# Two-layer hybrid trunk: gated recurrence, attention and a squared-ReLU MLP

A Trainium2 kernel in Tile, and a series of changes to it. Each change is traced through the code, then its result is given.

`trunk` runs `L = 2` layers over 1024 features and 1024 tokens, with the tokens held as two halves of `W = 512` columns. Each call of `op` records work for PE, ACT, DVE or SP, and `Op` derives `preds` from the `writers` and `readers` lists of the `Buf` or `Part` objects that it names. After everything is recorded, `prog.order()` fixes the issue order, a tile is made when its first user comes up, and `o.emit(o.on)` issues the instructions; the framework adds semaphores from the accesses in that order. Products with the weights run on F32R high and low parts, three matmuls for each 128 rows of the contraction, accumulating in PSUM. The MLP uses a two-by-two block scheme with seven products, named "11", "21", "22" and "t1" to "t4", whose hidden values pass through DRAM buffers from the `up` functions to `down`.

## The inputs

The reference program's inputs, by name, type and shape:

~~~text
x: float32 [1, 1024, 1024]
norm_mix: float32 [2, 1024]
w_in: float32 [2, 1024, 3584]
attn_out_gain: float32 [2, 512]
hgrn_lb_logits: float32 [2, 512]
hgrn_out_gain: float32 [2, 128]
w_out: float32 [2, 1024, 1024]
norm_mlp: float32 [2, 1024]
w_up: float32 [2, 1024, 4096]
w_down: float32 [2, 4096, 1024]
norm_final: float32 [1024]
~~~

## The kernel

This version passes the check below. Parts that the changes do not touch are left out, as marked.

~~~python
import heapq
import itertools
from contextlib import ExitStack
import numpy as np
import concourse.bass as bass
import concourse.tile as tile
from concourse import mybir
from concourse._compat import with_exitstack
F32 = mybir.dt.float32
F32R = mybir.dt.float32r
U32 = mybir.dt.uint32
AF = mybir.ActivationFunctionType
OP = mybir.AluOpType
D = 1024
S = 1024
L = 2
AH = 8
HH = 4
EPS = 1e-6
NEG = -1e30
KT = D // 128
NH = 2
W = 512
Q = 256
G_IN, G_OUT, G_UP, G_DN = 14, 4, 16, 16
G_LAYER = G_IN + G_OUT + G_UP + G_DN
SIDE = (0, 1)
LEVELS = (1, 2, 4, 8, 16, 32, 64)
MASKED = 5
EARLY = 10
COUNT = {"kk": 3, "slot": 71, "raw": 4, "trig": 2, "whi": 8, "wlo": 8, "ls": 4, "last": 2, "row": 2, "rc": 4, "z": 2, "gemm": 3, "sc": 2, "tr": 2, "acc": 1,
         "dram": 1 << 20, "const": 1 << 20}
LOOKAHEAD = {"PE": 60e3, "SP": 36e3}
PATIENCE = 5e3
RELEASE = {"PE": 200.0, "ACT": 190.0, "DVE": 190.0, "SP": 900.0}
TABLES = {"ln": "natural_log_exp_and_others", "sig": "sigmoid_and_others"}
def weave(*parts):
    live = [[0, *p] if isinstance(p, tuple) else [0, p, 1] for p in parts]
    while live:
        part = min(live, key=lambda p: p[0] / p[2])
        part[0] += 1
        if next(part[1], live) is live:
            live.remove(part)
class Buf:
    def __init__(self, name, tag, shape, dt, width=None):
        self.name, self.tag, self.shape, self.dt, self.width = name, tag, shape, dt, width
        self.tile, self.writers, self.readers, self.left = None, [], [], 0
        self.first, self.last, self.taken = None, None, False
    def __getitem__(self, key):
        return self.tile[key]
    @property
    def t(self):
        return self.tile if self.width is None else self.tile[:, :self.width]
class Part:
    def __init__(self, buf, start, stop):
        self.buf, self.start, self.stop = buf, start, stop
        self.writers, self.readers = [], []
    @property
    def t(self):
        return self.buf.tile[:, self.start:self.stop]
    def __getitem__(self, key):
        return self.t[key]
class Op:
    def __init__(self, index, engines, writes, reads, emit, table, join):
        self.index, self.engines, self.emit, self.table = index, engines, emit, table
        base = [getattr(b, "buf", b) for b in writes + reads]
        self.bufs = list(dict.fromkeys(base))
        self.preds, self.succs, self.writes, self.fresh = set(), [], list(dict.fromkeys(base[:len(writes)])), []
        self.ready, self.start, self.on = 0.0, None, None
        for b in reads:
            self.preds.update(b.writers)
            b.readers.append(self)
        for b in self.writes:
            if b.first is None:
                b.first = index
        for b in writes:
            self.preds.update(b.readers)
            if join:
                b.writers = b.writers + [self]
            else:
                self.preds.update(b.writers)
                b.writers, b.readers = [self], []
        self.preds.discard(self)
        for b in self.bufs:
# ... lines 85 to 89 left out
class Program:
    LATENCY = {"PE": 210.0, "ACT": 190.0, "DVE": 190.0, "SP": 1800.0}
    TABLE = 1280.0
    def __init__(self):
        self.ops = []
    def op(self, eng, cost, writes, reads, emit, table=None, join=False):
        engines = eng if isinstance(eng, dict) else {eng: cost}
        self.ops.append(Op(len(self.ops), engines, list(writes), list(reads), emit, table, join))
    def order(self):
# ... lines 99 to 122 left out
        for o in self.ops:
            if not o.waiting:
                arrive(o)
        now, done, out = 0.0, 0, []
        while done < len(self.ops):
# ... lines 128 to 187 left out
            if kind == "end":
# ... lines 189 to 194 left out
                for s in o.succs:
                    lag = 0.0 if s.engines.keys() == {o.on} and o.on != "SP" else self.LATENCY[o.on]
                    s.ready = max(s.ready, now + lag)
                    s.waiting -= 1
                    if not s.waiting:
                        seq += 1
                        heapq.heappush(events, (max(now, s.ready), seq, "ready", s))
# ... lines 202 to 209 left out
def trunk(ctx: ExitStack, tc: tile.TileContext, xT, wts, cols, trig, toep, lmask, ident_d, out):
    nc = tc.nc
    V, A, PE = nc.vector, nc.scalar, nc.tensor
    ctx.enter_context(tc.manual_schedule())
    const = ctx.enter_context(tc.tile_pool(name="const", bufs=1))
    sbuf = ctx.enter_context(tc.tile_pool(name="sbuf", bufs=1))
    psum = ctx.enter_context(tc.tile_pool(name="psum", bufs=1, space=bass.MemoryType.PSUM))
    dram = ctx.enter_context(tc.tile_pool(name="dram", bufs=1, space=bass.MemoryType.DRAM))
    pools = {t: sbuf for t in COUNT}
    pools.update({t: psum for t in ("gemm", "sc", "tr", "acc")}, dram=dram, const=const)
    C_MIX, C_MLP, C_FIN, C_ATT, C_HG, C_LB = 0, 16, 32, 40, 48, 50
# ... lines 221 to 235 left out
    def col(i):
        return colt[:, i:i + 1]
    def slot(name, dt=F32, shape=None, width=None):
        return Buf(name, "slot", shape or [128, W], dt, width)
    def bank(name, tag, width=None):
        return Buf(name, tag, [128, W], F32, width)
    def c_mm(n):
        return max(107.0, 2.3 + n / 2.4)
    def c_act(n):
        return 80.0 + 0.833 * n
    def c_tt(n):
        return 65.0 + 1.042 * n
    def c_ts(n):
        return 65.0 + 0.521 * n
    def tt(dst, a, b, kind, n=W, extra=()):
        op("DVE", c_tt(n), [dst[0]], [x[0] for x in (a, b) if x[0] is not None] + list(extra),
           lambda e: V.tensor_tensor(dst[1](), a[1](), b[1](), op=kind))
    def whole(b):
        return b, lambda: b.t
    def act(dst, src, func, n=W, bias=None, scale=1.0, table=None):
        op("ACT", c_act(n), [dst], [src] + ([bias] if bias else []),
           lambda e: A.activation(dst.t, src.t, func, bias=bias.t if bias else 0.0, scale=scale), table)
# ... lines 258 to 261 left out
    def scaled(hi, lo, src, scale, by, n=W, join=False):
        op("ACT", c_act(n), [hi[0]], [src[0], by], lambda e: A.activation(hi[1](), src[1](), AF.Copy, scale=scale()), join=join)
        op("DVE", c_tt(n) + 60, [lo[0]], [src[0], hi[0], by],
           lambda e: V.scalar_tensor_tensor(lo[1](), src[1](), scale(), hi[1]().bitcast(F32), op0=OP.mult, op1=OP.subtract),
           join=join)
    def hilo(src, name, pair=False):
        if pair:
            both = Buf(name, "kk", [128, 2 * W], F32R)
            hi, lo = Part(both, 0, W), Part(both, W, 2 * W)
        else:
            hi, lo = slot(name + "h", F32R), slot(name + "l", F32R)
        split(whole(hi), whole(lo), whole(src))
        return hi, lo
    def load(dst, view, src, nbytes, src_buf=None, join=False):
        op("SP", max(650.0, nbytes / 360.0), [dst], [src_buf] if src_buf else [], lambda e: nc.sync.dma_start(view(), src()), join=join)
    class Group:
        def __init__(self, g, name):
            self.g, self.name, self.pieces, self.halves = g, name, {}, {}
        def raw(self, i):
            h, j = divmod(i, 2)
            if h not in self.halves:
                raw = self.halves[h] = Buf(self.name, "raw", [128, 1024], F32)
                load(raw, lambda: raw.t, lambda: wts[self.g][:, h * 1024:(h + 1) * 1024], 1 << 19)
            raw = self.halves[h]
            return raw, lambda: raw[:, j * 512:(j + 1) * 512]
        def piece(self, i):
            if i not in self.pieces:
                self.pieces[i] = parts(self.raw(i), f"{self.name}{i}")
            return self.pieces[i]
    def parts(src, name):
        hi, lo = Buf(name + "h", "whi", [128, 512], F32R), Buf(name + "l", "wlo", [128, 512], F32R)
        split(whole(hi), whole(lo), src, 512)
        return hi, lo
    def gemm(ps, pieces, xs, ts=slice(0, W)):
        n = len(xs)
        for k0 in range(0, n, 2):
            (wh, wl), xx = pieces[k0 // 4], xs[k0:k0 + 2]
            def emit(e, k0=k0, wh=wh, wl=wl, xx=xx):
                for j in range(2):
                    k = k0 + j
                    cs = slice(k % 4 * 128, k % 4 * 128 + 128)
                    xh, xl = xx[j]
                    PE.matmul(ps.t, lhsT=wh[:, cs], rhs=xh[:, ts], start=k == 0, stop=False)
                    PE.matmul(ps.t, lhsT=wh[:, cs], rhs=xl[:, ts], start=False, stop=False)
                    PE.matmul(ps.t, lhsT=wl[:, cs], rhs=xh[:, ts], start=False, stop=k == n - 1)
            op("PE", 6 * c_mm(ts.stop - ts.start), [ps], [wh, wl] + [b for x in xx for b in x], emit)
    def gemm8(ps, grp, m, hf, acts):
        gemm(ps, [grp.piece(2 * m), grp.piece(2 * m + 1)], [x[hf] for x in acts])
    def gemm4(ps, grps, m, hf, acts, ts=slice(0, W)):
        gemm(ps, [grps[m // 4].piece(m % 4)], [x[hf] for x in acts], ts)
    def gemm_tok(ps, grp, acts, blk, j):
        hf, c = divmod(blk, 4)
        ts = slice(c * 128, (c + 1) * 128)
        for k0 in range(0, KT, 2):
            wh, wl = grp.piece(k0 // 2)
            xs = [acts[k][hf] for k in range(k0, k0 + 2)]
            def emit(e, k0=k0, xs=xs, wh=wh, wl=wl):
                o = ps[:, j * 256:(j + 1) * 256]
                for i in range(2):
                    cs = slice(i * 256, (i + 1) * 256)
                    xh, xl = xs[i][0][:, ts], xs[i][1][:, ts]
                    PE.matmul(o, lhsT=xh, rhs=wh[:, cs], start=k0 + i == 0, stop=False)
                    PE.matmul(o, lhsT=xl, rhs=wh[:, cs], start=False, stop=False)
                    PE.matmul(o, lhsT=xh, rhs=wl[:, cs], start=False, stop=k0 + i == KT - 1)
            op("PE", 6 * c_mm(256), [ps], [wh, wl] + [b for x in xs for b in x], emit)
    class Squares:
        def __init__(self, name, width=None):
            self.name, self.width, self.acc = name, width, None
        def add(self, x):
            sq, n = slot(self.name + "sq", width=self.width), self.width or W
            act(sq, x, AF.Square, n)
# ... lines 333 to 340 left out
                def emit(e):
                    PE.matmul(ps.t, lhsT=ones_r.t, rhs=ah.t, start=True, stop=False)
                    PE.matmul(ps.t, lhsT=ones_r.t, rhs=al.t, start=False, stop=True)
# ... lines 344 to 357 left out
    def stt(dst, a, scalar, b, n=W, by=colt, op1=OP.mult):
        op("DVE", c_tt(n) + 60, [dst[0]], [a[0], b[0]] + ([by] if callable(scalar) else []),
           lambda e: V.scalar_tensor_tensor(dst[1](), a[1](), scalar() if callable(scalar) else scalar, b[1](),
                                            op0=OP.mult, op1=op1))
    def norm_in(l, xs, hf, hs, rs, xsaved):
        if l:
            for k in range(KT):
                d, x = Buf(f"xd{k}_{hf}", "dram", [128, W], F32), xs[k][hf]
                load(d, lambda d=d: d.t, lambda x=x: x.t, 1 << 18, x)
                xsaved[k][hf] = d
        for k in range(KT):
            x, hi, lo = xs[k][hf], slot(f"n{l}{k}_{hf}h", F32R), slot(f"n{l}{k}_{hf}l", F32R)
            def gain(c=C_MIX + l * KT + k):
                return col(c)
            scaled(whole(hi), whole(lo), whole(x), gain, colt)
            hs[k][hf] = hi, lo
            yield
        r = rstd([xs[k][hf] for k in (4, 5, 6, 7, 0, 1, 2, 3)], D, f"n{l}{hf}", True)
        pt, rc = bank("rc", "tr"), Buf("rc", "rc", [128, 4], F32)
        def emit(e):
            for c in range(4):
                PE.transpose(pt[:, c:c + 1], r[0:1, c * 128:(c + 1) * 128], ident[0:1, 0:1])
        op("PE", 4 * 109.0, [pt], [r, ident], emit)
        op("ACT", 90.0, [rc], [pt], lambda e: A.copy(rc.t, pt[:, 0:4]))
        rs[hf] = r, rc
        yield
    def norm_out(xs, t0, width=W):
        r = rstd(xs[4:] + xs[:4], D, "fin", width=width)
        yield
        if width == Q:
            pairs = []
            for k in range(0, KT, 2):
                y = slot("y", shape=[128, 2, Q])
                for i in range(2):
                    op("ACT", c_act(Q) + 110, [y], [xs[k + i], colt], lambda e, y=y, i=i, k=k + i: A.activation(
                        y[:, i], xs[k].t, AF.Copy, scale=col(C_FIN + k)), join=True)
                pairs.append(y)
            for k, y in zip(range(0, KT, 2), pairs):
                tt(whole(y), whole(y), (r, lambda: r.t[:, None, :].to_broadcast([128, 2, Q])), OP.mult)
                op("SP", 730.0, [], [y], lambda e, k=k, y=y: nc.sync.dma_start(
                    out[k * 128:(k + 2) * 128, t0:t0 + Q].rearrange("(i p) t -> p i t", i=2), y.t))
                yield
            return
        for k in (4, 5, 6, 7, 0, 1, 2, 3):
            y = slot("y", width=width)
            stt(whole(y), whole(xs[k]), lambda k=k: col(C_FIN + k), whole(r), width)
            op("SP", 730.0, [], [y],
               lambda e, k=k, y=y: nc.sync.dma_start(out[k * 128:(k + 1) * 128, t0:t0 + width], y.t))
            yield
    def table():
        return [[None] * NH for _ in range(KT)]
    def rows(k, hf):
        return slice(k * 128, (k + 1) * 128), slice(hf * W, (hf + 1) * W)
    def load_x(src, k, hf):
        x = slot(f"x{k}_{hf}")
        i, j = rows(k, hf)
        saved = src and src[k][hf]
        if saved:
            load(x, lambda: x.t, lambda: saved.t, 1 << 18, saved)
        else:
            load(x, lambda: x.t, lambda: xT[i, j], 1 << 18)
        return x
    def fill(dst, value):
# ... lines 421 to 425 left out
    def emit(e):
        for _ in range(11):
            PE.matmul(warm[:, 0:128], lhsT=ones.t, rhs=ones.t, start=True, stop=True)
# ... lines 429 to 460 left out
    for l in range(L):
# ... lines 462 to 500 left out
                        def emit(e, v=v, ps=ps, j=j, c=cc * 2 + j, rc=rc):
                            src = ps[:, j * 256:(j + 1) * 256].rearrange("p (m d) -> p m d", m=2)
                            if e == "DVE":
                                V.tensor_scalar(v[:, j], src, rc[:, c:c + 1], None, op0=OP.mult)
                            else:
                                A.activation(v[:, j], src, AF.Copy, scale=rc[:, c:c + 1])
# ... lines 507 to 522 left out
            def emit(e):
                for c in range(n):
                    cs = slice(c * 128, (c + 1) * 128)
                    if transpose:
                        PE.transpose(dst[:, cs], a(c, cs), ident.t)
                    else:
                        PE.matmul(dst[:, cs], lhsT=a(c, cs), rhs=b(c, cs), start=True, stop=True)
            op("PE", n * (109.0 if transpose else 218.0), [dst], reads + [ident] * transpose, emit)
        def hgrn_rec(p, pr):
            for m in range(2):
                h = 2 * p + m
                last = None
                for hf in range(NH):
# ... lines 536 to 547 left out
                        def emit(e, pa=pa, z=z, k=k, g=g):
                            for c in range(2):
                                PE.matmul(pa[:, c * 192:c * 192 + 192], lhsT=k[:, (2 * g + c) * 128:(2 * g + c + 1) * 128],
                                          rhs=z[:, 2 * g + c, :], start=True, stop=True)
# ... lines 552 to 561 left out
                    for i, b in enumerate(LEVELS):
# ... lines 563 to 569 left out
                            def emit(e, pa=pa, k=k, q=q, b=b, by_half=by_half):
                                for c in range(4):
                                    PE.matmul(pa[0:128 - b, c * 64:c * 64 + 64], lhsT=k[:, c * 128:c * 128 + 128 - b],
                                              rhs=by_half(q)[:, c, :, 1, :], start=True, stop=True)
# ... lines 574 to 580 left out
                        else:
                            def emit(e, pa=pa, k=k, q=q, b=b):
                                for j in range(0, W, 2 * b):
                                    r = j % 128
                                    PE.matmul(pa[r:r + b, j // 2:j // 2 + b], lhsT=k[:, j:j + b], rhs=q[:, j + b:j + 2 * b],
                                              start=True, stop=True)
                            op("PE", 4 * 109.0, [pa], [k, q], emit)
                            for r in range(0, 128, 2 * b):
# ... lines 589 to 595 left out
                                op({"DVE": c_tt(4 * b), "ACT": c_act(4 * b)}, 0, [at], [pa, at], keep)
                        def half(x, s, b=b):
                            return lambda: x.t.rearrange("p (n s b) -> p n s b", s=2, b=b)[:, :, s, :]
                        def part(s, b=b, nb=nb, tv=tv):
                            return lambda: tv().rearrange("p (n s) -> p n s", s=2)[:, :, s:s + 1].to_broadcast([128, nb, b])
# ... lines 601 to 622 left out
                    for c in range(nc_):
# ... lines 624 to 627 left out
                        def emit(e, dst=dst, src=src, c=c, pkv=pkv, tots=tots, decay=decay):
                            kv = pkv[:, c * 128:(c + 1) * 128]
                            if src is None:
                                V.tensor_copy(dst(), kv)
                            else:
                                V.scalar_tensor_tensor(dst(), src(), tots[:, decay + c:decay + c + 1], kv,
                                                       op0=OP.mult, op1=OP.add)
                        op("DVE", 260.0, [db], [pkv, tots] + ([sb] if sb else []), emit)
                    po = bank("po", "acc")
                    def emit(e, po=po, v=v, at=at, st=st, start_=start_, q=q):
                        for c in range(4):
                            cs = slice(c * 128, (c + 1) * 128)
                            sc = st[:, cs] if c else start_ and start_.t
                            PE.matmul(po[:, cs], lhsT=v(c), rhs=at[:, cs], start=True, stop=sc is None)
                            if sc is not None:
                                PE.matmul(po[:, cs], lhsT=sc, rhs=q[:, cs], start=False, stop=True)
                    op("PE", 8 * 218.0, [po], v2 + [at, st, q] + ([start_] if start_ else []), emit)
                    r = rstd([po], 128, "ho", True)
                    t = slot("ho")
                    stt(whole(t), whole(po), lambda l=l: col(C_HG + l), whole(r))
                    tt(whole(t), whole(t), whole(gt), OP.mult)
                    keep_ = []
                    for y in hilo(t, "mh"):
                        d = Buf(f"mh{l}_{h}_{hf}_{len(keep_)}", "dram", [128, W], F32)
                        load(d, lambda d=d: d.t, lambda y=y: y.t.bitcast(F32), 1 << 18, y)
                        keep_.append(d)
                    hout[h][hf] = keep_
                    yield
        def attn_proj(u):
            grp = [Group(g0 + 8 + 3 * u + j, f"w{l}a{u}{j}") for j in range(3)]
            q4[u] = Buf(f"q4{l}{u}", "dram", [2, 32, 2, 4, W], F32)
            for hf in range(NH):
                trg = []
                for i in range(2):
                    t = Buf("trig", "trig", [128, W], F32)
                    load(t, lambda t=t: t.t, lambda i=i, hf=hf: trig[i][:, hf * W:(hf + 1) * W], 1 << 18)
                    tt(whole(t), whole(t), whole(rs[hf][0]), OP.mult)
                    trg.append(t)
                cs_, sn_ = trg
                for j in range(2):
                    pa = bank("psa", "gemm")
                    gemm8(pa, grp[j], 0, hf, hs)
                    pb = bank("psb", "gemm")
                    gemm8(pb, grp[j], 1, hf, hs)
                    t1, t2, t3, t4 = slot("t1"), slot("t2"), slot("t3"), slot("t4")
                    tt(whole(t1), whole(pa), whole(cs_), OP.mult)
                    tt(whole(t3), whole(pa), whole(sn_), OP.mult)
                    tt(whole(t2), whole(pb), whole(sn_), OP.mult)
                    tt(whole(t4), whole(pb), whole(cs_), OP.mult)
                    tt(whole(t1), whole(t1), whole(t2), OP.subtract)
                    tt(whole(t3), whole(t3), whole(t4), OP.add)
                    if j == 0:
                        qk_st[0, u, hf] = Buf(f"q{l}{u}{hf}", "dram", [2, 32, 2, 4, W], F32)
                    elif hf == 0:
                        qk_st[1, u] = [Buf(f"k{part}{l}{u}", "dram", [32, 2, 4, S], F32) for part in "hl"]
                    for o, t in ((0, t1), (1, t3)):
                        th, tl = hilo(t, "rt")
                        for part, y in enumerate((th, tl)):
                            if j == 0:
                                d = qk_st[0, u, hf]
                                load(d, lambda d=d, o=o, part=part: d[part, :, o], lambda y=y: y.t.bitcast(F32), 1 << 18, y, True)
                            else:
                                d = qk_st[1, u][part]
                                load(d, lambda d=d, o=o, hf=hf: d[:, o, :, hf * W:(hf + 1) * W], lambda y=y: y.t.bitcast(F32),
                                     1 << 18, y, True)
                        if j == 0 and hf == 1:
                            for part, y in enumerate((th, tl)):
                                z = slot("rp", F32R)
                                op("ACT", c_act(W), [z], [y], lambda e, z=z, y=y: A.copy(
                                    z.t.rearrange("p (r a) -> p r a", r=4), y.t.bitcast(F32).rearrange("p (a r) -> p r a", r=4)))
                                load(q4[u], lambda d=q4[u], o=o, part=part: d[part, :, o], lambda z=z: z.t.bitcast(F32),
                                     1 << 18, z, True)
                    yield
                    yield
            for b2 in range(4):
                ps = bank("psva", "gemm")
                for j in range(2):
                    gemm_tok(ps, grp[2], hs, b2 * 2 + j, j)
                for j in range(2):
# ... lines 707 to 715 left out
                    d, o = vd[u, b2 // 2], (b2 % 2 * 2 + j) * 128
                    load(d, lambda d=d, o=o: d[o:o + 128, :], lambda t=t: t.t.rearrange("p h d -> p (h d)").bitcast(F32),
                         1 << 18, t, True)
                yield
# ... lines 720 to 729 left out
            def __init__(self, h):
                self.u, self.hq, self.tiles = *divmod(h, 4), {}
# ... lines 732 to 748 left out
        def blocks(hd, n):
            for x in (n % 2 * 2, n % 2 * 2 + 1):
                if n < 2:
                    yield hd.q(0), 128 * x, slice(0, 128 * x + 128), 384 - 128 * x
                elif n < 4:
                    yield hd.q(1), 128 * x, slice(384 + 128 * x, 640 + 128 * x), 512
                else:
                    yield hd.q4(), 128 * x, slice(x, S, 4), 768
        class Stats:
            def __init__(self):
                self.buf, self.parts = Buf("ls", "ls", [128, 32], F32), {}
            def part(self, i):
                return self.parts.setdefault(i, Part(self.buf, i, i + 1))
            def all(self, cs):
                return [p for i, p in self.parts.items() if cs.start <= i < cs.stop]
        def scores(hd, n, st, at):
            sp, t, ps = [], None, None
            k2 = [hd.k(part) for part in range(2)]
            for i, (q, q0, keys, x0) in enumerate(blocks(hd, n)):
                w = len(range(*keys.indices(S)))
                if t is None or o + w > W:
                    t, ps, o = slot("sp"), bank("sc", "sc"), 0
                def emit(e, ps=ps, q=q, q0=q0, keys=keys, o=o, w=w):
                    for part, k in enumerate(k2):
                        PE.matmul(ps[:, o:o + w], lhsT=q[:, q0:q0 + 128], rhs=k[:, keys], start=part == 0, stop=part == 1)
                op("PE", 2 * c_mm(w), [ps], [q] + k2, emit, join=o > 0)
                def emit(e, ps=ps, t=t, o=o, w=w, m=st.part(at + i), x0=x0):
                    V.tensor_tensor_reduce(t[:, o:o + w], ps[:, o:o + w], tpt[:, x0:x0 + w], -0.125, 3e38,
                                           OP.add, OP.min, m.t)
                op("DVE", c_tt(w), [t, st.part(at + i)], [ps, tpt], emit, join=True)
                sp.append((t, o, w))
                o += w
            return sp
        def soft(sp, st, at):
            for i, (t, o, w) in enumerate(sp):
                m, sum_ = st.part(at + i), st.part(at + 8 + i)
                op("ACT", c_act(w) + 190, [t, sum_], [t, m], lambda e, t=t, o=o, w=w, m=m, sum_=sum_: A.activation(
                    t[:, o:o + w], t[:, o:o + w], AF.Exp, bias=m.t, scale=-1.0, accum_out=sum_.t), "ln", True)
        def rows_of(st, cs):
            n = cs.stop - cs.start
            pt = bank("lt", "tr")
            op("PE", 109.0, [pt], [*st.all(cs), ident], lambda e: PE.transpose(pt[0:n, 0:128], st.buf[:, cs], ident.t))
            row = Buf("lrow", "row", [32, 128], F32)
            op("ACT", c_act(128), [row], [pt], lambda e: A.copy(row[0:n, :], pt[0:n, 0:128]))
            d = Buf(f"l{next(serial)}", "dram", [n, 128], F32)
            load(d, lambda: d.t, lambda: row[0:n, :], 512 * n, row)
            return d
        def spread(d, s, name):
            rb = slot(name)
            for i in range(2):
                load(rb, lambda i=i: rb[64 * i:64 * i + 64, :],
                     lambda i=i: d[8 * s + 4 * i:8 * s + 4 * i + 4, :].rearrange("a b -> (a b)")[None].to_broadcast([64, W]),
                     1 << 17, d, True)
            return rb
        def divide(st, ar):
            cs = slice(8, 16)
            op("DVE", 110.0, st.all(cs), st.all(cs), lambda e: V.reciprocal(st.buf[:, cs], st.buf[:, cs]))
            rb = spread(rows_of(st, cs), 0, "rb")
            tt(whole(ar), whole(ar), whole(rb), OP.mult)
        def merge(st, ar, ar4):
            d = rows_of(st, slice(0, 32))
            ml, w = slot("ml", shape=[128, 4, 128]), slot("mw", shape=[128, 4, 128])
# ... lines 811 to 819 left out
            def v(s):
                return w, lambda: w[0:8, s, :].rearrange("p (a r) -> p a r", r=4)
            def both(x, s, step=1):
                return x[0:8, s:s + step + 1:step, :]
            tt(v(0), local(0), far(2), OP.min, 128)
# ... lines 825 to 843 left out
                    def part(i, x=x):
                        return x, lambda: x.t.rearrange("p (r h a) -> p r h a", r=2, h=2)[:, :, i, :]
# ... lines 846 to 852 left out
            def emit(e):
                for i, (t, o, _) in enumerate(sp):
                    for c in range(2):
                        PE.transpose(pt[:, i * 256 + c * 128:i * 256 + c * 128 + 128], t[:, o + c * 128:o + c * 128 + 128], ident.t)
# ... lines 857 to 859 left out
                def part(h, pp=pp):
                    return pp, lambda: pp.t.rearrange("p (c h a) -> p c h a", c=2, h=2)[:, :, h]
                split(part(0), part(1), (pt, lambda i=i: pt[:, i * 256:i * 256 + 256].rearrange("p (c a) -> p c a", c=2)), 256)
                vs = strided_values(u, x + i)
                def emit(e, pp=pp, vs=vs, i=i):
                    for c, v in enumerate(vs):
                        PE.matmul(po[:, i * 256:i * 256 + 256], lhsT=v[:, hq, :], rhs=pp[:, c * 256:c * 256 + 256],
                                  start=c == 0, stop=c == 1)
# ... lines 868 to 888 left out
                def emit(e, pt=pt, trs=trs):
                    for at, (i, kb) in enumerate(trs):
                        t, o, w = sp[i]
                        PE.transpose(pt[:, at * 128:at * 128 + 128], t[:, o + kb * 128:o + kb * 128 + 128], ident.t)
# ... lines 893 to 896 left out
                def emit(e, ph=ph, pl=pl, prods=prods, bi=bi):
                    at = 0
                    for vi, (v, c, w) in enumerate(prods):
                        first = (vi % 2 if n > 3 else vi + bi) == 0
                        final = vi % 2 == 1 if n > 3 else vi == len(prods) - 1 and bi == len(todo) - 1
                        for p in ph, pl:
                            PE.matmul(po[:, c:c + w], lhsT=v[:, hq, :], rhs=p[:, at:at + w], start=first and p is ph,
                                      stop=final and p is pl)
                        at += w
# ... lines 906 to 983 left out
        bo = {n: [] for n in ("11", "21", "22", "t1", "t2", "t3", "t4")}
        hf32, xmid = table(), table()
        def norm_up(hf):
            for k in range(KT):
                d, x = Buf(f"xm{l}_{k}_{hf}", "dram", [128, W], F32), xs[k][hf]
                load(d, lambda d=d: d.t, lambda x=x: x.t, 1 << 18, x)
                xmid[k][hf] = d
            r = rstd([xs[k][hf] for k in range(KT)], D, f"m{l}", True)
            yield
            for p in range(4):
                for k in (p, p + 4):
                    t = hf32[k][hf] = slot("mt")
                    stt(whole(t), whole(xs[k][hf]), lambda c=C_MLP + l * KT + k: col(c), whole(r))
                if hf == 0:
                    bo["11"].append(hilo(hf32[p][0], "b11", p < COUNT["kk"]))
                    bo["21"].append(hilo(hf32[p + 4][0], "b21"))
                else:
                    (b11, b12), (b21, b22) = hf32[p], hf32[p + 4]
                    bo["22"].append(hilo(b22, "b22"))
                    t3 = slot("t3")
                    tt(whole(t3), whole(b22), whole(b12), OP.subtract)
                    bo["t3"].append(hilo(t3, "bt3"))
                    tt(whole(b12), whole(b12), whole(b11), OP.subtract)
                    bo["t1"].append(hilo(b12, "bt1"))
                    tt(whole(b22), whole(b22), whole(b12), OP.subtract)
                    bo["t2"].append(hilo(b22, "bt2"))
                    tt(whole(b21), whole(b21), whole(b22), OP.subtract)
                    bo["t4"].append(hilo(b21, "bt4"))
                yield
        ao = {n: [None] * 16 for n in ("11", "21", "22", "t1", "t2", "t3", "t4")}
        def spill(n, j, t):
            d = ao[n][j] = Buf(f"a{l}{n}_{j}", "dram", [128, W], F32)
            load(d, lambda: d.t, lambda: t.t, 1 << 18, t)
        def relu2(t, src=None):
            def emit(e):
                A.activation(t.t, (src or t).t, AF.Relu)
                A.activation(t.t, t.t, AF.Square)
            op("ACT", 2 * c_act(W) + 170, [t], [src or t], emit)
        def group_up(j):
            return Group(g0 + G_IN + G_OUT + j, f"w{l}u{j}")
        def add_product(ps, piece, b, first=True):
            wh, wl = piece
            for k0 in range(0, 4, 2):
                xx = bo[b][k0:k0 + 2]
                def emit(e, k0=k0, xx=xx):
                    for k, (xh, xl) in enumerate(xx, k0):
                        cs = slice(k * 128, k * 128 + 128)
                        PE.matmul(ps.t, lhsT=wh[:, cs], rhs=xh.t, start=first and k == 0, stop=False, skip_group_check=True)
                        PE.matmul(ps.t, lhsT=wh[:, cs], rhs=xl.t, start=False, stop=False, skip_group_check=True)
                        PE.matmul(ps.t, lhsT=wl[:, cs], rhs=xh.t, start=False, stop=k == 3, skip_group_check=True)
                op("PE", 6 * c_mm(W), [ps], [wh, wl] + [b_ for x in xx for b_ in x], emit)
        def product(piece, b, tag):
            ps = bank("psu", tag)
            add_product(ps, piece, b)
            return ps
        def sums_of(grp):
# ... lines 1040 to 1048 left out
            yield parts(whole(s4), "s4")
        def operands(j, c11, c12, c21, c22):
            t2, t3, t4 = slot("t2"), slot("t3"), slot("t4")
            tt(whole(t3), whole(c22), whole(c12), OP.subtract)
            spill("t3", j, t3)
            tt(whole(c12), whole(c12), whole(c11), OP.subtract)
            spill("t1", j, c12)
            tt(whole(t2), whole(c22), whole(c12), OP.subtract)
            spill("t2", j, t2)
            tt(whole(t4), whole(c21), whole(t2), OP.subtract)
            spill("t4", j, t4)
        m1s = {}
        def up_early():
            for j in range(EARLY):
                grp = group_up(j)
                m1, c11 = slot("m1"), slot("c11")
                act(m1, product(grp.piece(0), "11", "sc"), AF.Copy)
                m1s[j] = m1
                tt(whole(c11), whole(m1), whole(product(grp.piece(1), "21", "gemm")), OP.add)
                relu2(c11)
                spill("11", j, c11)
                yield
        def up_rest(j):
            grp, m1, c11 = group_up(j), m1s[j], slot("c11")
            load(c11, lambda: c11.t, lambda d=ao["11"][j]: d.t, 1 << 18, ao["11"][j])
            sums = sums_of(grp)
            u2, u3, c12, c22 = (slot(n) for n in ("u2", "u3", "c12", "c22"))
            tt(whole(u2), whole(m1), whole(product(next(sums), "t2", "tr")), OP.add)
            s1 = next(sums)
            tt(whole(u3), whole(u2), whole(product(next(sums), "t3", "gemm")), OP.add)
            p = product(s1, "t1", "sc")
            tt(whole(c22), whole(u3), whole(p), OP.add)
            relu2(c22)
            spill("22", j, c22)
            add_product(p, next(sums), "22", False)
            tt(whole(c12), whole(u2), whole(p), OP.add)
            relu2(c12)
            tt(whole(u3), whole(u3), whole(product(grp.piece(3), "t4", "tr")), OP.add)
            relu2(u3)
            spill("21", j, u3)
            operands(j, c11, c12, u3, c22)
        def up_all(j):
# ... lines 1091 to 1094 left out
            act(m1, chain, AF.Copy)
            tt(whole(c11), whole(m1), whole(product(grp.piece(1), "21", "sc")), OP.add)
            relu2(c11)
            spill("11", j, c11)
            add_product(chain, next(sums), "t2", False)
            act(u2, chain, AF.Copy)
            p = product(next(sums), "t1", "tr")
            add_product(chain, next(sums), "t3", False)
            act(u3, chain, AF.Copy)
            tt(whole(c22), whole(u3), whole(p), OP.add)
            relu2(c22)
            spill("22", j, c22)
            add_product(chain, grp.piece(3), "t4", False)
            relu2(c21, chain)
            spill("21", j, c21)
            add_product(p, next(sums), "22", False)
            tt(whole(c12), whole(u2), whole(p), OP.add)
            relu2(c12)
            operands(j, c11, c12, c21, c22)
        weave((out_part(0, xs, (1,)), 8), (norm_up(0), 5))
        weave(up_early())
        weave(norm_up(1))
        for j in range(16):
            if j < EARLY:
                up_rest(j)
            else:
                up_all(j)
        xs = table()
        g = g0 + G_IN + G_OUT + G_UP
        sums = [slot("s") for _ in range(16)]
        def raw(j, c, n, name):
            t = Buf(f"w{l}d{name}{j}", "raw", [128, 512 * n], F32)
            load(t, lambda: t.t, lambda at=g + j: wts[at][:, 512 * c:512 * (c + n)], n << 18)
            return [(t, lambda i=i: t[:, 512 * i:512 * i + 512]) for i in range(n)]
        def w_s1(j):
            a21, a22 = raw(j, 2, 2, "b")
            tt(whole(sums[j]), a21, a22, OP.add)
            return whole(sums[j])
        def w_11(j):
            a11, = raw(j, 1, 1, "a")
            tt(whole(sums[j]), whole(sums[j]), a11, OP.subtract)
            return a11
        def w_s3(j):
            a11, a21 = raw(j, 1, 2, "c")
            t = slot("s3")
            tt(whole(t), a11, a21, OP.subtract)
            return whole(t)
        def w_s4(j):
            a12, = raw(j, 0, 1, "d")
            tt(whole(sums[j]), a12, whole(sums[j]), OP.subtract)
            return whole(sums[j])
        def down(n, weight, banks, into, first=True, tail=0):
            def operands(j):
                t = slot("al")
                load(t, lambda t=t: t.t, lambda d=ao[n][j]: d.t, 1 << 18, ao[n][j])
                return *hilo(t, "a"), *parts(weight(j), f"w{l}d{n}{j}")
            def step(j, q, th, tl, wh, wl):
                ps = banks[q]
                def emit(e, cs=slice(q * 128, q * 128 + 128)):
                    PE.matmul(ps.t, lhsT=wh[:, cs], rhs=th.t, start=first and j == 0, stop=False, skip_group_check=True)
                    PE.matmul(ps.t, lhsT=wh[:, cs], rhs=tl.t, start=False, stop=False, skip_group_check=True)
                    PE.matmul(ps.t, lhsT=wl[:, cs], rhs=th.t, start=False, stop=j == 15, skip_group_check=True)
                op("PE", 3 * c_mm(W), [ps], [wh, wl, th, tl], emit)
                if j < 15:
                    return
                for half, hf in into:
                    m = 4 * half + q
                    if xs[m][hf] is None:
                        xs[m][hf] = load_x(xmid, m, hf)
                    tt(whole(xs[m][hf]), whole(xs[m][hf]), whole(ps), OP.add)
            together = 16 - tail
            for j in range(together):
                have = operands(j)
                for q in range(4):
                    step(j, q, *have)
                yield
            have = [operands(j) for j in range(together, 16)]
            for q in range(4) if tail else ():
                for j in range(together, 16):
                    step(j, q, *have[j - together])
                yield
        def banks(*tags):
            return [bank("psd", t) for t in tags]
        some, rest = ("gemm", "gemm", "gemm", "acc"), ("sc", "sc", "tr", "tr")
        weave(down("t1", w_s1, banks(*rest), ((1, 1), (0, 1))))
        chain = banks(*some)
        weave(down("11", w_11, chain, ((0, 0),)))
        weave(down("t2", lambda j: whole(sums[j]), chain, ((0, 1),), False))
        weave(down("t3", w_s3, chain, ((1, 1),), False))
        weave(down("t4", lambda j: raw(j, 3, 1, "e")[0], chain, ((1, 0),), False))
        weave(down("21", lambda j: raw(j, 0, 1, "f")[0], banks(*rest), ((0, 0),)))
        final = down("22", w_s4, banks(*some), ((0, 1),), tail=4)
        if l + 1 < L:
            hs, rs, xsaved = table(), {}, table()
            after = [norm_in(l + 1, xs, hf, hs, rs, xsaved) for hf in range(NH)]
            weave((final, 16), (after[0], 9))
            weave(after[1])
            continue
        weave((final, 16), (norm_out([x[0] for x in xs], 0), 9))
        weave(norm_out([x[1] for x in xs], W))
    loaded = "ln"
    for o in prog.order():
        for b in o.fresh:
            single = b.tag in ("dram", "const")
            b.tile = pools[b.tag].tile(b.shape, b.dt, name=b.name, tag=b.name if single else b.tag,
                                       bufs=1 if single else COUNT[b.tag])
        if o.on == "ACT" and o.table and o.table != loaded:
            loaded = o.table
            A.preload_act_table_set(TABLES[o.table])
        o.emit(o.on)
def _constants():
    half = 32
    inv = (np.float32(10000.0) ** (-np.arange(half, dtype=np.float32) / np.float32(half))).astype(np.float32)
    ang = np.arange(S, dtype=np.float32)[:, None] * inv[None, :]
    trig = np.stack([np.repeat(np.cos(ang).T, 4, axis=0), np.repeat(np.sin(ang).T, 4, axis=0)]).astype(np.float32)
# ... lines 1210 to 1217 left out
    lm = np.zeros((128, MASKED, 64), np.float32)
    for n, b in enumerate(LEVELS[:MASKED]):
        odd = i[(i // b) % 2 == 1]
        lm[:, n, :] = (j // (2 * b) == odd // (2 * b)) & ((j // b) % 2 == 0)
# ... lines 1222 to 1262 left out
def kernel(**inputs):
# ... lines 1264 to 1270 left out
    for name, v in (("x", xT), ("wts", wts), ("cols", cols), ("trig", trig), ("toep", toep), ("lm", lm),
                    ("eye", eye)):
        arrays[f"in_{name}_dram"] = v
        args.append(nc.dram_tensor(f"in_{name}_dram", v.shape, mybir.dt.from_np(v.dtype), kind="ExternalInput").ap())
    args.append(nc.dram_tensor("out_0_dram", (D, S), F32, kind="ExternalOutput").ap())
# ... lines 1276 to 1280 left out
~~~

## The check

Each version is built for the chip and then run in the instruction-level simulator with its race detector on. The run must end, and the outputs must be finite and agree with the reference within bounds. A version can fail by a data race (a PSUM bank conflict among them), a semaphore race, a deadlock, NaN or inf, wrong values, a read of memory that it has not written, or a refusal by the build. The simulator fills memory that was never written with NaN and refuses most reads of bytes that still belong to an earlier tile. Tile gives a tile its slot at its first write; tiles of one tag take their slots in the order in which the code first writes them, while other ready work may be reordered; a deadlock over slots is found when the kernel is built.

## Change 1, to the kernel above

~~~diff
--- before.py
+++ after.py
@@ -398,7 +398,7 @@
                     out[k * 128:(k + 2) * 128, t0:t0 + Q].rearrange("(i p) t -> p i t", i=2), y.t))
                 yield
             return
-        for k in (4, 5, 6, 7, 0, 1, 2, 3):
+        for k in range(KT):
             y = slot("y", width=width)
             stt(whole(y), whole(xs[k]), lambda k=k: col(C_FIN + k), whole(r), width)
             op("SP", 730.0, [], [y],
@@ -1007,7 +1007,7 @@
                     bo["t1"].append(hilo(b12, "bt1"))
                     tt(whole(b22), whole(b22), whole(b12), OP.subtract)
                     bo["t2"].append(hilo(b22, "bt2"))
-                    tt(whole(b21), whole(b21), whole(b22), OP.subtract)
+                    tt(whole(b21), whole(b22), whole(b21), OP.subtract)
                     bo["t4"].append(hilo(b21, "bt4"))
                 yield
         ao = {n: [None] * 16 for n in ("11", "21", "22", "t1", "t2", "t3", "t4")}
~~~

The change makes `norm_out` write its full-width output tiles in order of `k` from 0, and swaps the operands of the subtraction in `norm_up` that forms `b21` for `bt4`. Two things are to be checked: whether the sign of `bt4` matches the sign with which `up_rest` and `up_all` add its product, and whether each `y` in `norm_out` reaches the rows of `out` belonging to its `k`.

`norm_up` at `hf == 1` turns `b22` into t2 and stores its split in `bo["t2"]`. The swapped line then leaves t2 − b21 in `b21`, where the kernel above leaves b21 − t2. `up_rest` uses the stored split in `tt(whole(u3), whole(u3), whole(product(grp.piece(3), "t4", "tr")), OP.add)`, and `up_all` uses it in `add_product(chain, grp.piece(3), "t4", False)`, which accumulates in PSUM. Both add, and `u3`, `chain` and `piece(3)` are untouched.

The sum ahead of `relu2` therefore loses piece(3)·(b21 − t2) where it should gain it. It is off by twice that product for all 16 `j`. The values leave through `spill("21", ...)` and, by way of `operands`, `spill("t4", ...)`. `down("21", ...)` and `down("t4", ...)` add them into `xs[m][0]` for all eight `m`.

In `norm_out`, `k` takes each of 0 to 7 once. `xs[k]`, `col(C_FIN + k)` and `out[k * 128:(k + 1) * 128, t0:t0 + width]` share it, so every `y` reaches its own rows. The first 512 tokens leave the MLP with wrong values.

Verdict: it gives wrong values.

Result: the version gave wrong values.

~~~text
output 0 (1, 1024, 1024): relative error 8.931e-01 (under 2e-2 is asked for); farthest at (0, 2, 177): 50.741111755371094 for -113.72947692871094
~~~

## Change 2, to the kernel above

~~~diff
--- before.py
+++ after.py
@@ -688,8 +688,9 @@
                                 load(d, lambda d=d, o=o, part=part: d[part, :, o], lambda y=y: y.t.bitcast(F32), 1 << 18, y, True)
                             else:
                                 d = qk_st[1, u][part]
-                                load(d, lambda d=d, o=o, hf=hf: d[:, o, :, hf * W:(hf + 1) * W], lambda y=y: y.t.bitcast(F32),
-                                     1 << 18, y, True)
+                                load(d, lambda d=d, o=o, hf=hf: d.t.rearrange("i o h (r a) -> i o h r a", r=4)[
+                                    :, o, :, :, hf * 128:hf * 128 + 128], lambda y=y: y.t.bitcast(F32).rearrange(
+                                        "p (r a) -> p r a", r=4), 1 << 18, y, True)
                         if j == 0 and hf == 1:
                             for part, y in enumerate((th, tl)):
                                 z = slot("rp", F32R)
~~~

The change makes `attn_proj` store each half of the keys to `qk_st[1, u]` as four runs of 128 columns, placed 256 columns apart. Two things are to be checked: whether the store's source and destination patterns pair the same elements and together fill the buffer, and whether each column that `scores` reads through `k[:, keys]` holds the token that `keys` and the bias at `x0` assume.

The source view `"p (r a) -> p r a"` cuts the 512 columns of `y` into four runs of 128, so run r, position a is token 512·hf + 128·r + a. The destination puts it at column 256·r + 128·hf + a. Both sides walk 128 rows, 4 runs and 128 positions in one order. Half 0 fills the lower 128 of every 256 columns and half 1 the upper, so the store is consistent and all 1024 columns are written.

The code that fills `k` and `scores` itself are unchanged, and the kernel above stores token t at column t. Now columns 128–255 hold tokens 512–639 and columns 256–383 hold tokens 128–255. `blocks` still counts `keys` in tokens. At n = 0, x = 1 the queries are 128–255 and `keys` is `slice(0, 256)`, with the bias at `x0` = 256.

Those queries meet tokens 512–639, which lie in their future, under the bias meant for their own block. The values in `vd` stay in token order through `d[o:o + 128, :]`, so the weights of the six displaced 128-column blocks also multiply other tokens' values. The attention output is wrong.

Verdict: it gives wrong values.

Result: the version gave wrong values.

~~~text
output 0 (1, 1024, 1024): relative error 7.332e-01 (under 2e-2 is asked for); farthest at (0, 833, 470): 57.83399963378906 for -54.71462631225586
~~~

## Change 3, to the kernel above

~~~diff
--- before.py
+++ after.py
@@ -1143,35 +1143,25 @@
             a12, = raw(j, 0, 1, "d")
             tt(whole(sums[j]), a12, whole(sums[j]), OP.subtract)
             return whole(sums[j])
-        def down(n, weight, banks, into, first=True, tail=0):
-            def operands(j):
+        def down(n, weight, banks, into, first=True):
+            for j in range(16):
                 t = slot("al")
                 load(t, lambda t=t: t.t, lambda d=ao[n][j]: d.t, 1 << 18, ao[n][j])
-                return *hilo(t, "a"), *parts(weight(j), f"w{l}d{n}{j}")
-            def step(j, q, th, tl, wh, wl):
-                ps = banks[q]
-                def emit(e, cs=slice(q * 128, q * 128 + 128)):
-                    PE.matmul(ps.t, lhsT=wh[:, cs], rhs=th.t, start=first and j == 0, stop=False, skip_group_check=True)
-                    PE.matmul(ps.t, lhsT=wh[:, cs], rhs=tl.t, start=False, stop=False, skip_group_check=True)
-                    PE.matmul(ps.t, lhsT=wl[:, cs], rhs=th.t, start=False, stop=j == 15, skip_group_check=True)
-                op("PE", 3 * c_mm(W), [ps], [wh, wl, th, tl], emit)
-                if j < 15:
-                    return
-                for half, hf in into:
-                    m = 4 * half + q
-                    if xs[m][hf] is None:
-                        xs[m][hf] = load_x(xmid, m, hf)
-                    tt(whole(xs[m][hf]), whole(xs[m][hf]), whole(ps), OP.add)
-            together = 16 - tail
-            for j in range(together):
-                have = operands(j)
-                for q in range(4):
-                    step(j, q, *have)
-                yield
-            have = [operands(j) for j in range(together, 16)]
-            for q in range(4) if tail else ():
-                for j in range(together, 16):
-                    step(j, q, *have[j - together])
+                th, tl = hilo(t, "a")
+                wh, wl = parts(weight(j), f"w{l}d{n}{j}")
+                for q, ps in enumerate(banks):
+                    def emit(e, ps=ps, cs=slice(q * 128, q * 128 + 128), wh=wh, wl=wl, th=th, tl=tl, j=j):
+                        PE.matmul(ps.t, lhsT=wh[:, cs], rhs=th.t, start=first and j == 0, stop=False, skip_group_check=True)
+                        PE.matmul(ps.t, lhsT=wh[:, cs], rhs=tl.t, start=False, stop=False, skip_group_check=True)
+                        PE.matmul(ps.t, lhsT=wl[:, cs], rhs=th.t, start=False, stop=j == 15, skip_group_check=True)
+                    op("PE", 3 * c_mm(W), [ps], [wh, wl, th, tl], emit)
+                    if j < 15:
+                        continue
+                    for half, hf in into:
+                        m = 4 * half + q
+                        if xs[m][hf] is None:
+                            xs[m][hf] = load_x(xmid, m, hf)
+                        tt(whole(xs[m][hf]), whole(xs[m][hf]), whole(ps), OP.add)
                 yield
         def banks(*tags):
             return [bank("psd", t) for t in tags]
@@ -1183,7 +1173,7 @@
         weave(down("t3", w_s3, chain, ((1, 1),), False))
         weave(down("t4", lambda j: raw(j, 3, 1, "e")[0], chain, ((1, 0),), False))
         weave(down("21", lambda j: raw(j, 0, 1, "f")[0], banks(*rest), ((0, 0),)))
-        final = down("22", w_s4, banks(*some), ((0, 1),), tail=4)
+        final = down("22", w_s4, banks(*some), ((0, 1),))
         if l + 1 < L:
             hs, rs, xsaved = table(), {}, table()
             after = [norm_in(l + 1, xs, hf, hs, rs, xsaved) for hf in range(NH)]
~~~

The change folds `operands` and `step` of `down` into one loop over `j` and the banks, and drops the `tail` grouping of the last four `j` in `final`. Two things are to be checked: whether each `emit`, run later, uses the `ps`, weights and operands of its own `j` and `q`, and whether the slots and banks taken while `final` is woven with its partner can all be released.

`emit` takes `ps=ps`, `cs`, `wh=wh, wl=wl, th=th, tl=tl, j=j` as defaults when it is defined, and the load binds `t=t` and `d=ao[n][j]`. `first` is one value for each call of `down`. The 16 × 4 emits run later, from `prog.order()`, and each keeps its own set. Every op lists its `ps` as written, so `preds` chains j = 0 to 15 on each bank. `start` is true only at j = 0, and the additions into `xs` read `ps` after j = 15.

The six other calls set no `tail` and ran all 16 `j` in this order already. `final` still yields 16 times, now once for each `j`, where it was 12 + 4. Each `j` takes three slots, one `raw`, one `whi` and one `wlo`, last read by ops of that same `j`; the tail held four operand sets together, so demand falls.

The four banks are three `gemm` and one `acc`. Their release needs only the 64 matmul ops of `final` and its additions to `xs[m][1]`. The partner works on `xs[k][0]` and makes nothing that `final` reads. The 16 `xs` tiles, at most 16 `sums`, at most 16 split tiles of the partner and three for a `j` make 51 of 71 slots, which leaves 20 for the tiles of `rstd`, so no wait closes a circle.

Verdict: it passes the check.

Result: the version passed the check.

## Change 4, to the kernel above

This one passes the check and is taken as given; a later change starts from it.

~~~diff
--- before.py
+++ after.py
@@ -1148,14 +1148,20 @@
                 t = slot("al")
                 load(t, lambda t=t: t.t, lambda d=ao[n][j]: d.t, 1 << 18, ao[n][j])
                 return *hilo(t, "a"), *parts(weight(j), f"w{l}d{n}{j}")
-            def step(j, q, th, tl, wh, wl):
-                ps = banks[q]
+            def step(j, q, th, tl, wh, wl, end=None):
+                ps, ts = banks[q], slice(0, W)
+                if end:
+                    ps, ts = end[q][1], slice(end[q][1].start, end[q][1].stop)
                 def emit(e, cs=slice(q * 128, q * 128 + 128)):
-                    PE.matmul(ps.t, lhsT=wh[:, cs], rhs=th.t, start=first and j == 0, stop=False, skip_group_check=True)
-                    PE.matmul(ps.t, lhsT=wh[:, cs], rhs=tl.t, start=False, stop=False, skip_group_check=True)
-                    PE.matmul(ps.t, lhsT=wl[:, cs], rhs=th.t, start=False, stop=j == 15, skip_group_check=True)
-                op("PE", 3 * c_mm(W), [ps], [wh, wl, th, tl], emit)
+                    PE.matmul(ps.t, lhsT=wh[:, cs], rhs=th.t[:, ts], start=first and j == 0, stop=False, skip_group_check=True)
+                    PE.matmul(ps.t, lhsT=wh[:, cs], rhs=tl.t[:, ts], start=False, stop=False, skip_group_check=True)
+                    PE.matmul(ps.t, lhsT=wl[:, cs], rhs=th.t[:, ts], start=False, stop=j == 15, skip_group_check=True)
+                op("PE", 3 * c_mm(ts.stop - ts.start), [ps], [wh, wl, th, tl], emit)
                 if j < 15:
+                    return
+                if end:
+                    x = end[q][0]
+                    tt(whole(x), whole(x), whole(ps), OP.add, Q)
                     return
                 for half, hf in into:
                     m = 4 * half + q
~~~

## Change 5, on top of change 4

~~~diff
--- before.py
+++ after.py
@@ -55,6 +55,11 @@
     def __init__(self, buf, start, stop):
         self.buf, self.start, self.stop = buf, start, stop
         self.writers, self.readers = [], []
+    @classmethod
+    def of(cls, buf, start, stop):
+        part = cls(buf, start, stop)
+        part.writers, part.readers = list(buf.writers), list(buf.readers)
+        return part
     @property
     def t(self):
         return self.buf.tile[:, self.start:self.stop]
@@ -1112,8 +1117,7 @@
             relu2(c12)
             operands(j, c11, c12, c21, c22)
         weave((out_part(0, xs, (1,)), 8), (norm_up(0), 5))
-        weave(up_early())
-        weave(norm_up(1))
+        weave((up_early(), 10), (norm_up(1), 5))
         for j in range(16):
             if j < EARLY:
                 up_rest(j)
@@ -1143,7 +1147,7 @@
             a12, = raw(j, 0, 1, "d")
             tt(whole(sums[j]), a12, whole(sums[j]), OP.subtract)
             return whole(sums[j])
-        def down(n, weight, banks, into, first=True, tail=0):
+        def down(n, weight, banks, into, first=True, tail=0, ends=(None,)):
             def operands(j):
                 t = slot("al")
                 load(t, lambda t=t: t.t, lambda d=ao[n][j]: d.t, 1 << 18, ao[n][j])
@@ -1175,10 +1179,16 @@
                     step(j, q, *have)
                 yield
             have = [operands(j) for j in range(together, 16)]
-            for q in range(4) if tail else ():
-                for j in range(together, 16):
-                    step(j, q, *have[j - together])
-                yield
+            for end in ends if tail else ():
+                if end:
+                    (half, hf), = into
+                    for m in range(KT):
+                        ps = [Part.of(banks[m % 4], end.start, end.stop)] if m // 4 == half else []
+                        xend[end.start].append([Part.of(xs[m][hf], end.start, end.stop), *ps])
+                for q in range(4):
+                    for j in range(together, 16):
+                        step(j, q, *have[j - together], end and xend[end.start][4 * half:4 * half + 4])
+                    yield
         def banks(*tags):
             return [bank("psd", t) for t in tags]
         some, rest = ("gemm", "gemm", "gemm", "acc"), ("sc", "sc", "tr", "tr")
@@ -1189,15 +1199,22 @@
         weave(down("t3", w_s3, chain, ((1, 1),), False))
         weave(down("t4", lambda j: raw(j, 3, 1, "e")[0], chain, ((1, 0),), False))
         weave(down("21", lambda j: raw(j, 0, 1, "f")[0], banks(*rest), ((0, 0),)))
-        final = down("22", w_s4, banks(*some), ((0, 1),), tail=4)
-        if l + 1 < L:
+        xend = {0: [], Q: []}
+        last = l + 1 == L
+        if last:
+            for m in range(4):
+                if xs[m][1] is None:
+                    xs[m][1] = load_x(xmid, m, 1)
+        final = down("22", w_s4, banks(*some), ((0, 1),), tail=4, ends=(slice(0, Q), slice(Q, W)) if last else (None,))
+        if not last:
             hs, rs, xsaved = table(), {}, table()
             after = [norm_in(l + 1, xs, hf, hs, rs, xsaved) for hf in range(NH)]
             weave((final, 16), (after[0], 9))
             weave(after[1])
             continue
         weave((final, 16), (norm_out([x[0] for x in xs], 0), 9))
-        weave(norm_out([x[1] for x in xs], W))
+        for t0 in 0, Q:
+            weave(norm_out([x[0] for x in xend[t0]], W + t0, Q))
     loaded = "ln"
     for o in prog.order():
         for b in o.fresh:
~~~

The change weaves `up_early` with `norm_up(1)` and, in the last layer, finishes the second half's `final` product and norm in two column halves through `Part.of`. Two things are to be checked: whether the `slot` tiles and PSUM banks held by both woven generators can be released in first-write order, and whether the lists copied by `Part.of` order every access to `banks` and `xs` that touches the same columns.

`up_early` reads weights and `bo["11"]`, `bo["21"]`, which `norm_up(0)` filled in the preceding weave. `norm_up(1)` fills the other five lists and rewrites only `hf32` tiles, whose splits are separate buffers, so neither generator waits for the other. On entry 8 `xs[k][1]`, 8 `hf32[k][0]` and 10 split tiles take 26 slots. Each of the four steps of `norm_up(1)` nets six more, to 50 with a peak of 51; ten `m1` and one `c11` make 62 of 71. Every `sc` and `gemm` bank is freed by its own `act` or `tt`.

At the tail of `final`, `banks[q].writers` holds the op of j = 11, and `xs[m][1].writers` holds the addition of "t2" (m < 4) or "t3". `Part.of` copies these lists, and from there on only parts are used. Ops j = 12 to 15 chain on the part of the bank, the addition rewrites the part of `xs`, and `norm_out` reads that same part.

Columns 0–255 and 256–511 are disjoint, and the framework keeps apart a DVE read of one half and a PE write of the other, which share a bank. `start` is false there, so, as the Trainium skill's PSUM page states, no written bits are cleared and the matmuls accumulate.

Verdict: it passes the check.

Result: the version passed the check.

## Change 6, on top of change 5

~~~diff
--- before.py
+++ after.py
@@ -1213,8 +1213,7 @@
             weave(after[1])
             continue
         weave((final, 16), (norm_out([x[0] for x in xs], 0), 9))
-        for t0 in 0, Q:
-            weave(norm_out([x[0] for x in xend[t0]], W + t0, Q))
+        weave(norm_out([x[1] for x in xs], W))
     loaded = "ln"
     for o in prog.order():
         for b in o.fresh:
~~~

The change replaces the two `norm_out` calls of width `Q` on the parts in `xend` with one full-width call on the buffers `xs[m][1]`. Two things are to be checked: whether the full-width reads of `xs[m][1]` are ordered after the additions that `step` makes through the parts in `xend`, and whether the `W`-wide path of `norm_out` writes every column of the second half of `out`.

`step` with an `end` adds through `x = end[q][0]`, a `Part`, so `Op` runs `b.writers, b.readers = [self], []` on that part and leaves the lists of `xs[m][1]` alone. For m = 0 to 3 the buffer's own `writers` still names the addition of `down("t2", ...)`. `norm_out([x[1] for x in xs], W)` lists the buffers as reads, so its squares and its `stt` get their edges to `xs` from that addition, or from that of "t3" for m = 4 to 7. No edge leads from the additions of "22" to them.

An op is ready once its `preds` have ended (`if not s.waiting:`). The squares are ready after "t2" and "t3", with the products "t4", "21" and "22" still ahead: 64 ops of `3 * c_mm(W)` each for "t4" and "21", and 48 such ops with 32 of half width for "22", about 41 µs of PE time for each product. The `stt` ops then wait only for `r`. Nothing holds these reads until the additions of "22", so they can be issued first; the semaphores follow issue order, and such reads see `xs[m][1]` without "22".

The `W` path does write eight blocks of 128 rows at columns 512–1023, so all of the second half of `out` is written. Its rows 0–511 then come from sums that lack one product.

Verdict: it gives wrong values.

Result: the version gave wrong values.

~~~text
output 0 (1, 1024, 1024): relative error 6.357e-02 (under 2e-2 is asked for); farthest at (0, 770, 482): -78.67150115966797 for -91.89691162109375
~~~
